# A change to a kernel

A Trainium2 kernel in Tile for eight cores. Each change is traced through the code before it is run; then its result is given, and at the end why.

## The inputs

From the reference program:

~~~python
D_MODEL = 1024
BATCH = 1
SEQ = 512
DEPTH = 1
CTX_LEN = 256
GRID_W = 64
CHUNK = 64
EPS = 1e-6
GLA_HEADS = 4
GLA_DK = D_MODEL // 2
GLA_DV = D_MODEL
GLA_DK_HEAD = GLA_DK // GLA_HEADS
GLA_DV_HEAD = GLA_DV // GLA_HEADS
GLA_RANK = 16
GLA_TAU = 16.0
MLSTM_HEADS = 4
MLSTM_DK = D_MODEL // 2
MLSTM_DV = D_MODEL
MLSTM_DK_HEAD = MLSTM_DK // MLSTM_HEADS
MLSTM_DV_HEAD = MLSTM_DV // MLSTM_HEADS
MLSTM_CONV = 3
D_FF = -(-8 * D_MODEL // (3 * 256)) * 256
IN_SIZES = (GLA_DK, GLA_DK, GLA_DV, GLA_DV, 2 * GLA_RANK,
            MLSTM_DK, MLSTM_DK, MLSTM_DV, MLSTM_DV, 4 * MLSTM_HEADS,
            2 * D_MODEL)
N_IN = sum(IN_SIZES)
kernel_name = 'hybrid_gla_mlstm_prefix_dit_block'
_first_inputs = setup_float32
_narrow_inputs = setup_float32
~~~

The reference program's inputs, by name, type and shape, before any split over the cores:

~~~text
x: bfloat16 [1, 512, 1024]
c: bfloat16 [1, 1024]
ctx: bfloat16 [1, 256, 1024]
c_ctx: bfloat16 [1024]
w_ada: bfloat16 [1, 1024, 6144]
b_ada: bfloat16 [1, 6144]
norm1_g: bfloat16 [1, 1024]
w_in: bfloat16 [1, 1024, 8240]
gla_w_up: bfloat16 [1, 2, 16, 512]
gla_b_dec: bfloat16 [1, 2, 512]
gla_norm_g: bfloat16 [1, 1024]
mlstm_conv_w: bfloat16 [1, 3, 1024]
mlstm_conv_b: bfloat16 [1, 1024]
mlstm_b_gate: bfloat16 [1, 4, 4]
mlstm_norm_g: bfloat16 [1, 1024]
w_br_gla: bfloat16 [1, 1024, 1024]
w_br_mlstm: bfloat16 [1, 1024, 1024]
w_out: bfloat16 [1, 1024, 1024]
norm2_g: bfloat16 [1, 1024]
w_ffn_in: bfloat16 [1, 1024, 5632]
w_ffn_out: bfloat16 [1, 2816, 1024]
final_g: bfloat16 [1024]
~~~

## The kernel

This version passes the check below. Parts that the changes do not touch are left out, as marked.

~~~python
from concourse import mybir, bass
from concourse.masks import make_identity
from concourse.replica_groups import get_hbm_peer
BF = mybir.dt.bfloat16
F32 = mybir.dt.float32
U16 = mybir.dt.uint16
I32 = mybir.dt.int32
NWARM = 10
ALU = mybir.AluOpType
ACT = mybir.ActivationFunctionType
AX = mybir.AxisListType
G8 = [list(range(8))]
ALL8 = ("core_a", "core_b", "hbm")
EPS = 1e-6
ISQ = 128.0 ** -0.5
def input_shard_spec():
    return {
        "c": (None, ALL8),
        "c_ctx": (ALL8,),
        "w_ada": (None, ALL8, None),
        "w_br_gla": (None, None, "hbm"),
        "w_br_mlstm": (None, None, "hbm"),
        "w_out": (None, "hbm", None),
        "w_ffn_out": (None, "hbm", None),
    }
def kernel(tc, ins, outs):
    nc = tc.nc
    v, s, g, pe, sp = nc.vector, nc.scalar, nc.gpsimd, nc.tensor, nc.sync
    def after(a, b, why="order"):
        a = getattr(a, "ins", a)
        b = getattr(b, "ins", b)
        tc.add_manual_dep(a, b.name, mybir.DependencyInfo(mybir.DependencyClass.Sync, mybir.DependencyReason.DATA), reason=why)
    with tc.sbuf_pool(name="sb", bufs=1) as P, tc.psum_pool(name="ps", bufs=8) as PS:
        def bank(dt=F32, shape=None):
            return PS.tile(shape or ([128, 512] if dt == F32 else [128, 1024]), dt, name="bank", tag="bank")
        cc2 = P.tile([128, 2], BF, name="cc2")
        sp.dma_start(out=cc2[:, 0:1], in_=ins["c"].rearrange("o p -> p o"))
        s.dma_start(out=cc2[:, 1:2], in_=ins["c_ctx"].rearrange("(p o) -> p o", o=1))
        bigA = P.tile([128, 22528], BF, name="bigA", tag="bigA")
        bigB = P.tile([128, 12544], BF, name="bigB", tag="bigB")
# ... lines 41 to 49 left out
        wrm = P.tile([128, 512], BF, name="wrm")
        v.memset(wrm[:], 0.0)
        vec = P.tile([128, 128], BF, name="vec")
        v.memset(vec[:], 0.0)
        epsz = P.tile([128, 1], F32, name="epsz")
        v.memset(epsz[:], EPS)
        dum = P.tile([128, 8], F32, name="dum")
        v.memset(dum[:], 1.0)
        s.activation(dum[:, 6:7], dum[:, 7:8], ACT.Tanh)
        ident = P.tile([128, 128], BF, name="ident")
# ... lines 60 to 62 left out
        vec2 = P.tile([64, 128], BF, name="vec2")
        v.memset(vec2[:], 0.0)
        wupf = P.tile([33, 2, 512], BF, name="wupf")
# ... lines 66 to 71 left out
        bgt = P.tile([128, 16], BF, name="bgt")
        s.dma_start(out=bgt[:], in_=ins["mlstm_b_gate"][0:1].rearrange("o a h -> o (a h)").to_broadcast([128, 16]))
        wup = P.tile([33, 256], BF, name="wup")
        onesb = P.tile([128, 128], BF, name="onesb")
        v.memset(onesb[:], 1.0)
        def warm(b_, n):
            for _ in range(n):
                pe.matmul(b_[:], lhsT=wrm[:, 0:128], rhs=wrm[:], start=True, stop=True)
        pw0 = bank()
        warm(pw0, NWARM)
        th2 = P.tile([128, 2], F32, name="th2")
        s.activation(th2[:], cc2[:], ACT.Tanh, scale=0.5)
        sc2 = P.tile([128, 2], BF, name="sc2")
# ... lines 85 to 90 left out
        modA = P.tile([128, 32], F32, name="modA")
        i_modA = v.tensor_copy(modA[:], pm[:, 0:32])
        agA = P.tile([128, 8, 32], F32, name="agA")
# ... lines 94 to 97 left out
        def late(d_):
            after(d_, i_modA)
            return d_
# ... lines 101 to 108 left out
        adb = P.tile([128, 4096], BF, name="adb")
        late(sp.dma_start(out=adb[:], in_=ins["w_ada"][0, :, 2048:6144]))
        wg = P.tile([128, 8, 1024], BF, name="wg")
        late(sp.dma_start(out=wg[:, :, 0:512], in_=win[:, :, bass.ds(typ * 512 + 6192, 512)]))
        late(sp.dma_start(out=wg[:, :, 512:1024], in_=win[:, :, bass.ds(typ * 512 + 7216, 512)]))
        wbr = P.tile([128, 16, 512], BF, name="wbr")
        late(sp.dma_start(out=wbr[:, 0:8, :], in_=ins["w_br_gla"][0].rearrange("(k p) n -> p k n", p=128)))
        late(sp.dma_start(out=wbr[:, 8:16, :], in_=ins["w_br_mlstm"][0].rearrange("(k p) n -> p k n", p=128)))
        wo = P.tile([128, 4, 1024], BF, name="wo")
        late(sp.dma_start(out=wo[:], in_=ins["w_out"][0].rearrange("(k p) n -> p k n", p=128)))
        xres = P.tile([128, 1024], BF, name="xres")
        late(sp.dma_start(out=xres[:], in_=ins["x"][0, bass.ds(hd * 128, 128), :]))
        fing = P.tile([128, 512], BF, name="fing")
        late(sp.dma_start(out=fing[:], in_=ins["final_g"].rearrange("(o d) -> o d", o=1)[:, bass.ds(typ * 512, 512)].to_broadcast([128, 512])))
        def rsqrt(pool, out, in_, n, tag):
            w_ = in_.shape[-1]
            xm = pool.tile([128, w_], F32, name="xm" + tag)
            tm = pool.tile([128, w_], F32, name="tm" + tag)
            v.tensor_scalar(out=xm[:], in0=in_, scalar1=1.0 / n, scalar2=EPS, op0=ALU.mult, op1=ALU.add)
            v.tensor_scalar(out=out.bitcast(I32), in0=xm[:].bitcast(I32), scalar1=-0.5, scalar2=1597463007.0, op0=ALU.mult, op1=ALU.add)
            for _ in range(2):
                v.tensor_tensor(out=tm[:], in0=out, in1=out, op=ALU.mult)
                v.scalar_tensor_tensor(out=tm[:], in0=tm[:], scalar=-0.5, in1=xm[:], op0=ALU.mult, op1=ALU.mult)
                v.scalar_tensor_tensor(out=out, in0=tm[:], scalar=1.5, in1=out, op0=ALU.add, op1=ALU.mult)
        uT = bigB[:, 6400:12544].rearrange("p (k t) -> p k t", k=8)
        scr = bigB[:, 6400:12544].rearrange("p (a d) -> p a d", a=6)
        junk = P.tile([128, 1024], BF, name="junk")
        junk2 = P.tile([128, 1024], BF, name="junk2")
        ssq = P.tile([128, 6], F32, name="ssq")
        rst = P.tile([128, 6], F32, name="rst")
        dgx = P.tile([128, 6, 128], BF, name="dgx")
        vecT = P.tile([128, 128], F32, name="vecT")
        mod1 = P.tile([128, 16, 2], F32, name="mod1")
        scl = P.tile([128, 8, 2], F32, name="scl")
        def norm1(colmajor):
            def squares(pr):
                a = 2 * pr
                s.activation(scr[:, a, :], xt[:, a, :], ACT.Square, accum_out=ssq[:, a:a + 1])
                v.scalar_tensor_tensor(out=scr[:, a + 1, :], in0=xt[:, a + 1, :], scalar=1.0, in1=xt[:, a + 1, :], op0=ALU.mult, op1=ALU.mult, accum_out=ssq[:, a + 1:a + 2])
            def scales(pr):
                a = 2 * pr
                s.activation(rst[:, a:a + 2], ssq[:, a:a + 2], ACT.Sqrt, scale=1.0 / 1024, bias=epsz[:])
                v.reciprocal(out=rst[:, a:a + 2], in_=rst[:, a:a + 2])
                for a2 in range(2):
                    v.tensor_scalar(out=dgx[:, a + a2, :], in0=ident[:], scalar1=rst[:, a + a2:a + a2 + 1], scalar2=None, op0=ALU.mult)
            squares(0)
            squares(1)
            scales(0)
            squares(2)
            scales(1)
            pv = bank(BF)
            pe.transpose(pv[:, 0:128], vec[:], ident[:])
            v.tensor_copy(vecT[:], pv[:, 0:128])
            v.tensor_reduce(out=mod1[:].rearrange("p a b -> p (a b)"), in_=agA[:].rearrange("p r f -> p f r"), axis=AX.X, op=ALU.add)
            v.tensor_tensor(out=mod1[:], in0=mod1[:], in1=vecT[:, 0:16, None].to_broadcast([128, 16, 2]), op=ALU.add)
            v.scalar_tensor_tensor(out=scl[:], in0=mod1[:, 8:16, :], scalar=1.0, in1=vecT[:, 48:56, None].to_broadcast([128, 8, 2]), op0=ALU.add, op1=ALU.mult)
            scales(2)
            for ci in (1, 0):
                nt = 2 if ci else 4
                for dt in range(8):
                    if ci == 0 or dt % 2 == 0:
                        pt = bank()
                    b0 = 256 * (dt % 2) if ci else 0
                    for a2 in range(nt):
                        t_ = a2 if ci else 2 + a2
                        pe.matmul(pt[:, b0 + a2 * 128:b0 + a2 * 128 + 128], lhsT=xt[:, t_, dt * 128:dt * 128 + 128], rhs=dgx[:, t_, :], start=True, stop=True)
                    o = uT[:, dt, 0:256] if ci else uT[:, dt, 256:768]
                    i_ = pt[:, b0:b0 + nt * 128]
                    if colmajor and ci == 0:
                        i_ = i_.rearrange("p (r w) -> p w r", r=8)
                        o = o.rearrange("p (w r) -> p w r", r=8)
                    if dt % 2 == 0:
                        v.tensor_scalar(out=o, in0=i_, scalar1=scl[:, dt, ci:ci + 1], scalar2=mod1[:, dt, ci:ci + 1], op0=ALU.mult, op1=ALU.add)
                    else:
                        i_n = s.activation(o, i_, ACT.Identity, scale=scl[:, dt, ci:ci + 1], bias=mod1[:, dt, ci:ci + 1])
            return i_n
        uB = P.tile([128, 8, 128], BF, name="uB")
        wfi = P.tile([128, 8, 2816], BF, name="wfi", tag="bigA")
        wfin = ins["w_ffn_in"][0].rearrange("(k p) n -> p k n", p=128)
        def load_wfi(q0, w_):
            a = sp.dma_start(out=wfi[:, :, q0:q0 + w_], in_=wfin[:, :, bass.ds(typ * 1408 + q0, w_)])
            b = sp.dma_start(out=wfi[:, :, 1408 + q0:1408 + q0 + w_], in_=wfin[:, :, bass.ds(typ * 1408 + 2816 + q0, w_)])
            return a, b
        for q0, w_ in ((0, 512), (512, 512)):
            load_wfi(q0, w_)
        wfo = None
        vT2 = P.tile([128, 64], F32, name="vT2")
        def vectors2():
            pv2 = bank(BF)
            pe.transpose(pv2[:, 0:64], vec2[:], ident[0:64, 0:64])
            v.tensor_copy(vT2[:], pv2[:, 0:64])
        def triangles(Q):
            U = Q.tile([128, 128], BF, name="U")
            L = Q.tile([128, 128], BF, name="L")
            g.affine_select(out=U[:], in_=onesb[:], pattern=[[1, 128]], compare_op=ALU.is_ge, fill=0.0, base=0, channel_multiplier=-1)
            g.affine_select(out=L[:], in_=onesb[:], pattern=[[-1, 128]], compare_op=ALU.is_ge, fill=0.0, base=0, channel_multiplier=1)
            return U, L
        sendy = P.tile([128, 8, 256], BF, name="sendy")
        recvy = P.tile([128, 8, 256], BF, name="recvy")
        def gate_proj():
            for vh in range(2):
                po = bank()
                for k in range(8):
                    pe.matmul(po[:], lhsT=wA[:, k, 544 + 128 * vh:544 + 128 * vh + 128], rhs=uT[:, k, 256:768], start=k == 0, stop=k == 7)
                yield vh, po
        gt = P.tile([128, 2, 512], BF, name="gt")
        modB = P.tile([128, 32], F32, name="modB")
        def gate_mm(b):
            pg = bank()
            for nb in range(4):
                for k in range(8):
                    pe.matmul(pg[:, 128 * nb:128 * nb + 128], lhsT=wg[:, k, 512 * b + 128 * nb:512 * b + 128 * nb + 128], rhs=uB[:, k, :], start=k == 0, stop=k == 7)
            return pg
        def gate_fin(b, pg, prev=None):
            a_ = s.activation(gt[:, b, :], pg[:], ACT.Tanh, scale=0.5)
            if prev is not None:
                after(a_, prev)
        def branch_gate(b):
            gate_fin(b, gate_mm(b))
        def mod_rest():
            pm2 = bank()
            for j in range(32):
                pe.matmul(pm2[:, j:j + 1], lhsT=adb[:, 128 * j:128 * j + 128], rhs=sc2[:, 0:1], start=True, stop=True)
            return pm2
        with tc.If(typ == 1) as cmp:
            with tc.sbuf_pool(name="mls", bufs=1) as Q:
                CS = ISQ
                qp = Q.tile([128, 514], BF, name="qp")
                kpl = Q.tile([128, 514], BF, name="kpl")
                kpc = Q.tile([128, 258], BF, name="kpc")
                kT = Q.tile([128, 768], BF, name="kT")
                qT = Q.tile([128, 512], BF, name="qT")
                vS = Q.tile([128, 6, 258], BF, name="vS")
                sg = Q.tile([128, 2, 512], BF, name="sg")
                thg = Q.tile([128, 2, 512], BF, name="thg")
                onesf = Q.tile([128, 128], F32, name="onesf")
                Uf = Q.tile([128, 2, 128], F32, name="Uf")
                idf = Q.tile([128, 128], F32, name="idf")
                mbig = Q.tile([128, 2, 128], BF, name="mbig")
                selrb = Q.tile([6, 6, 128], BF, name="selrb")
                mp = Q.tile([128, 2, 7], F32, name="mp")
                i_n = norm1(True)
                U, L = triangles(Q)
                g.memset(onesf[:], 1.0)
                for d in range(2):
                    g.tensor_copy(Uf[:, d, :], (U, L)[d][:])
                g.tensor_copy(idf[:], ident[:])
                for t_, n_ in ((qp, 514), (kpl, 514), (kpc, 258)):
                    g.memset(t_[:, 0:1], 0.0)
                    g.memset(t_[:, n_ - 1:n_], 0.0)
                g.memset(vS[:, :, 256:257], 1.0)
                g.memset(mp[:], 0.0)
                after(s.activation(dum[:, 1:2], epsz[:], ACT.Softplus, scale=-1.0), i_n)
                pgt = bank()
                for j in range(6):
                    for k in range(8):
                        pe.matmul(pgt[:, 16 * j:16 * j + 16], lhsT=uT[:, k, 128 * j:128 * j + 128], rhs=wA[:, k, 512:528], start=k == 0, stop=k == 7)
                ordr = ([0, 1, 2, 3, 4, 5], [1, 0, 5, 4, 3, 2])
                pgv = pgt[:, 0:96].rearrange("p (j a h) -> p j a h", a=4, h=4)[:, :, :, bass.ds(hd, 1)].rearrange("p j a o -> p j (a o)")
                bgh = Q.tile([128, 4], F32, name="bgh")
                v.tensor_copy(bgh[:], bgt[:].rearrange("p (a h) -> p a h", h=4)[:, :, bass.ds(hd, 1)].rearrange("p a o -> p (a o)"))
                gh = Q.tile([128, 6, 4], F32, name="gh")
                v.tensor_tensor(out=gh[:], in0=pgv, in1=bgh[:, None, :].to_broadcast([128, 6, 4]), op=ALU.add)
                gif = Q.tile([128, 2, 2, 6], F32, name="gif")
                v.tensor_copy(gif[:, :, 0, :], gh[:, :, 0:2].rearrange("p k c -> p c k"))
                v.tensor_copy(gif[:, :, 1, 0:2], gh[:, 1::-1, 2:4].rearrange("p k c -> p c k"))
                v.tensor_copy(gif[:, :, 1, 2:6], gh[:, 5:1:-1, 2:4].rearrange("p k c -> p c k"))
                lf = Q.tile([128, 2, 6], F32, name="lf")
                s.activation(lf[:], gif[:, 1], ACT.Softplus, scale=-1.0)
                s.activation(dum[:, 5:6], lf[:, 0, 0:1], ACT.Exp, scale=0.0)
                def values(j, on_vector=False):
                    pvv = bank()
                    for k in range(8):
                        pe.matmul(pvv[:, 0:256], lhsT=uT[:, k, 128 * j:128 * j + 128], rhs=wA[:, k, 256:512], start=k == 0, stop=k == 7)
                    (v.tensor_copy if on_vector else s.copy)(vS[:, j, 0:256], pvv[:, 0:256])
                values(0)
                values(1)
                pb = bank()
                for d in range(2):
                    pe.matmul(pb[:, 6 * d:6 * d + 6], lhsT=Uf[:, d, :], rhs=lf[:, d, :], start=True, stop=True)
                pe.matmul(pb[:, 12:24], lhsT=onesf[:], rhs=lf[:].rearrange("p a b -> p (a b)"), start=True, stop=True)
                bt = Q.tile([128, 2, 2, 6], F32, name="bt")
                v.tensor_scalar(out=bt[:].rearrange("p a b c -> p (a b c)"), in0=pb[:, 0:24], scalar1=-1.0, scalar2=None, op0=ALU.mult)
                acol = Q.tile([128, 2, 6], F32, name="acol")
                v.tensor_tensor(out=acol[:], in0=gif[:, 0], in1=bt[:, 0], op=ALU.subtract)
                pk2 = bank()
                for k in range(8):
                    pe.matmul(pk2[:, 0:256], lhsT=wA[:, k, 0:128], rhs=uT[:, k, 0:256], start=k == 0, stop=k == 7)
                s.copy(kpc[:, 1:257], pk2[:, 0:256])
                pr_ = bank()
                for d in range(2):
                    pe.transpose(pr_[0:6, 128 * d:128 * d + 128], acol[:, d, :], idf[:])
                ar = Q.tile([6, 2, 128], F32, name="ar")
                v.tensor_copy(ar[:].rearrange("p a b -> p (a b)"), pr_[0:6, 0:256])
                cm = Q.tile([6, 2, 128], F32, name="cm")
                v.tensor_tensor_scan(out=cm[:, 0, :], data0=ar[:, 0, :], data1=ar[:, 0, :], initial=-3.0e38, op0=ALU.max, op1=ALU.max)
                v.tensor_tensor_scan(out=cm[:, 1, ::-1], data0=ar[:, 1, ::-1], data1=ar[:, 1, ::-1], initial=-3.0e38, op0=ALU.max, op1=ALU.max)
                amx = Q.tile([6, 2, 6], F32, name="amx")
                v.tensor_tensor(out=amx[:, 0, :], in0=idf[0:6, 0:6], in1=cm[:, 0, 127:128].to_broadcast([6, 6]), op=ALU.mult)
                v.tensor_tensor(out=amx[:, 1, :], in0=idf[0:6, 0:6], in1=cm[:, 1, 0:1].to_broadcast([6, 6]), op=ALU.mult)
                vectors2()
                tap = Q.tile([128, 8], F32, name="tap")
                for t in range(2):
                    g.tensor_copy(tap[:, 3 * t:3 * t + 3], vT2[:, 24:48].rearrange("p (t a) -> p t a", a=8)[:, :, bass.ds(hd + 4 * t, 1)].rearrange("p t o -> p (t o)"))
                    g.tensor_copy(tap[:, 6 + t:7 + t], vT2[:, bass.ds(hd + 48 + 4 * t, 1)])
                dgc = Q.tile([128, 6, 128], BF, name="dgc")
                for i in range(6):
                    g.tensor_scalar(out=dgc[:, i, :], in0=ident[:], scalar1=tap[:, i:i + 1], scalar2=None, op0=ALU.mult)
                uTc = uT[:, :, 256:768].rearrange("p k (w r) -> p k r w", r=8)
                for r in range(2):
                    g.tensor_copy(uB[:, :, 64 * r:64 * r + 64], uTc[:, :, bass.ds(hd * 2 + r, 1), :].rearrange("p k o w -> p k (o w)"))
                for d in range(2):
                    g.tensor_scalar(out=mbig[:, d, :], in0=(U, L)[d][:], scalar1=-1.0e30, scalar2=1.0e30, op0=ALU.mult, op1=ALU.add)
                g.tensor_copy(selrb[:], idf[0:6, 0:6, None].to_broadcast([6, 6, 128]))
                pk = bank()
                for k in range(8):
                    pe.matmul(pk[:], lhsT=wA[:, k, 0:128], rhs=uT[:, k, 256:768], start=k == 0, stop=k == 7)
                s.copy(kpl[:, 1:513], pk[:])
                pa = bank()
                pe.matmul(pa[:, 0:12], lhsT=onesf[0:6, :], rhs=amx[:].rearrange("p a b -> p (a b)"), start=True, stop=True)
                pq = bank()
                for k in range(8):
                    pe.matmul(pq[:], lhsT=wA[:, k, 128:256], rhs=uT[:, k, 256:768], start=k == 0, stop=k == 7)
                s.copy(qp[:, 1:513], pq[:])
                def conv(ci):
                    src, n_, wi, dst = ((kpc, 256, 1, kT[:, 0:256]), (kpl, 512, 1, kT[:, 256:768]), (qp, 512, 0, qT[:]))[ci]
                    pc = bank()
                    for j in range(3):
                        pe.matmul(pc[:, 0:n_], lhsT=dgc[:, 3 * wi + j, :], rhs=src[:, j:j + n_], start=j == 0, stop=j == 2)
                    s.activation(dst, pc[:, 0:n_], ACT.Silu, bias=tap[:, 6 + wi:7 + wi])
                ab = Q.tile([128, 2, 6], F32, name="ab")
                v.tensor_copy(ab[:].rearrange("p a b -> p (a b)"), pa[:, 0:12])
                mp = Q.tile([128, 2, 7], F32, name="mp")
                g.memset(mp[:], 0.0)
                for d in range(2):
                    v.tensor_tensor_scan(out=mp[:, d, 1:7], data0=ab[:, d, :], data1=bt[:, 1, d, :], initial=0.0, op0=ALU.max, op1=ALU.add)
                mx6 = Q.tile([6, 2, 6], F32, name="mx6")
                v.tensor_tensor(out=mx6[:], in0=mp[0:6, :, 0:6], in1=idf[0:6, None, 0:6].to_broadcast([6, 2, 6]), op=ALU.mult)
                m6 = Q.tile([6, 2], F32, name="m6")
                v.tensor_reduce(out=m6[:], in_=mx6[:], axis=AX.X, op=ALU.add)
                Mr = Q.tile([6, 2, 128], F32, name="Mr")
                for d in range(2):
                    v.tensor_scalar(out=Mr[:, d, :], in0=cm[:, d, :], scalar1=m6[:, d:d + 1], scalar2=None, op0=ALU.max)
                wrow = Q.tile([6, 2, 128], F32, name="wrow")
                for d in range(2):
                    v.tensor_scalar(out=wrow[:, d, :], in0=Mr[:, d, :], scalar1=m6[:, d:d + 1], scalar2=None, op0=ALU.subtract)
                wrowb = Q.tile([6, 2, 128], BF, name="wrowb")
                i_w = s.activation(wrowb[:], wrow[:], ACT.Exp, scale=-1.0)
                Mh = Q.tile([6, 2, 2, 128], BF, name="Mh")
                v.tensor_copy(Mh[:, 0], Mr[:])
                v.tensor_tensor(out=Mh[:, 1], in0=Mr[:], in1=Mh[:, 0], op=ALU.subtract)
                mlast = Q.tile([128, 2, 6], F32, name="mlast")
                v.tensor_tensor(out=mlast[:], in0=ab[:], in1=mp[:, :, 0:6], op=ALU.max)
                wkd = Q.tile([128, 2, 2, 6], F32, name="wkd")
                v.tensor_tensor(out=wkd[:, 0], in0=acol[:], in1=mlast[:], op=ALU.subtract)
                v.tensor_tensor(out=wkd[:, 1], in0=mp[:, :, 0:6], in1=mlast[:], op=ALU.subtract)
                s.activation(wkd[:], wkd[:], ACT.Exp)
                v.tensor_scalar(out=wkd[:, 0], in0=wkd[:, 0], scalar1=CS, scalar2=None, op0=ALU.mult)
                after(s.activation(dum[:, 3:4], wkd[:, 1, 0, 0:1], ACT.Silu, scale=0.0), i_w)
                values(2)
                conv(0)
                conv(1)
                conv(2)
                values(5)
                E = [Q.tile([128, 4, 128], BF, name=f"E{d}") for d in range(2)]
                def intra(d):
                    pM = bank()
                    pe.matmul(pM[:], lhsT=ident[:], rhs=mbig[:, d, None, :].to_broadcast([128, 4, 128]), start=True, stop=False)
                    for l in range(4):
                        pos = ordr[d].index(l + 2)
                        pe.matmul(pM[:, 128 * l:128 * l + 128], lhsT=selrb[:, pos, :], rhs=Mh[:, 0, d, :], start=False, stop=False)
                        pe.matmul(pM[:, 128 * l:128 * l + 128], lhsT=selrb[:, pos, :], rhs=Mh[:, 1, d, :], start=False, stop=l == 3)
                    for l in range(4):
                        pos = ordr[d].index(l + 2)
                        s.activation(E[d][:, l, :], pM[:, 128 * l:128 * l + 128], ACT.Exp, scale=-1.0, bias=acol[:, d, pos:pos + 1])
                s.activation(dum[:, 4:5], qT[:, 0:1], ACT.Exp, scale=0.0)
                intra(0)
                pt = bank(BF)
                for j in range(6):
                    pe.transpose(pt[:, 128 * j:128 * j + 128], kT[:, 128 * j:128 * j + 128], ident[:])
                values(3, True)
                intra(1)
                values(4, True)
                pmc = bank()
                for d in range(2):
                    pe.transpose(pmc[:, 6 * d:6 * d + 6], Mr[:, d, :], idf[0:6, 0:6])
                wfl = Q.tile([128, 2, 6], F32, name="wfl")
                pmv = pmc[:, 0:12].rearrange("p (a b) -> p a b", a=2)
                v.scalar_tensor_tensor(out=wfl[:], in0=pmv, scalar=-1.0, in1=bt[:, 0], op0=ALU.mult, op1=ALU.subtract)
                s.activation(wfl[:], wfl[:], ACT.Exp)
                gp = gate_proj()
                hg = Q.tile([128, 2], F32, name="hg")
                g.tensor_scalar(out=hg[:], in0=vT2[:, bass.ds(hd * 2 + 16, 2)], scalar1=0.5, scalar2=None, op0=ALU.mult)
                kw = Q.tile([128, 2, 6, 128], BF, name="kw")
                ptv = pt[:, 0:768].rearrange("p (j c) -> p j c", j=6)
                wk0, wk1 = wkd[:, 0, 0, :], wkd[:, 0, 1, :]
                v.tensor_tensor(out=kw[:, 0, 0:5, :], in0=ptv[:, 0:5, :], in1=wk0[:, 0:5, None].to_broadcast([128, 5, 128]), op=ALU.mult)
                v.tensor_tensor(out=kw[:, 1, 0:2, :], in0=ptv[:, 0:2, :], in1=wk1[:, 1::-1, None].to_broadcast([128, 2, 128]), op=ALU.mult)
                v.tensor_tensor(out=kw[:, 1, 3:6, :], in0=ptv[:, 3:6, :], in1=wk1[:, 4:1:-1, None].to_broadcast([128, 3, 128]), op=ALU.mult)
                Cst = Q.tile([128, 2, 6, 258], BF, name="Cst")
                for i in range(5):
                    for d in range(2):
                        j = ordr[d][i]
                        pkv = bank()
                        pe.matmul(pkv[:, 0:257], lhsT=kw[:, d, j, :], rhs=vS[:, j, 0:257], start=True, stop=True)
                        if i == 0:
                            s.copy(Cst[:, d, 1, 0:257], pkv[:, 0:257])
                        else:
                            v.scalar_tensor_tensor(out=Cst[:, d, i + 1, 0:257], in0=Cst[:, d, i, 0:257], scalar=wkd[:, 1, d, i:i + 1], in1=pkv[:, 0:257], op0=ALU.mult, op1=ALU.add)
                    if i == 0:
                        psn = bank()
                        for l in range(4):
                            pe.matmul(psn[:, 128 * l:128 * l + 128], lhsT=kT[:, 256 + 128 * l:384 + 128 * l], rhs=qT[:, 128 * l:128 * l + 128], start=True, stop=True)
                        W = [Q.tile([128, 4, 128], BF, name=f"W{d}") for d in range(2)]
                        qd = [Q.tile([128, 4, 128], BF, name=f"qd{d}") for d in range(2)]
                        for d in range(2):
                            v.scalar_tensor_tensor(out=W[d][:].rearrange("p a b -> p (a b)"), in0=psn[:], scalar=CS, in1=E[d][:].rearrange("p a b -> p (a b)"), op0=ALU.mult, op1=ALU.mult)
                        for d in range(2):
                            pQ = bank()
                            for l in range(4):
                                pos = ordr[d].index(l + 2)
                                pe.matmul(pQ[:, 128 * l:128 * l + 128], lhsT=selrb[:, pos, :], rhs=wrowb[:, d, :], start=True, stop=True)
                            v.tensor_tensor(out=qd[d][:].rearrange("p a b -> p (a b)"), in0=qT[:], in1=pQ[:], op=ALU.mult)
                    if i in (0, 4):
                        vh, po = next(gp)
                        s.activation(thg[:, vh, :], po[:], ACT.Tanh, scale=0.5)
                        g.tensor_scalar(out=sg[:, vh, :], in0=thg[:, vh, :], scalar1=1.0, scalar2=hg[:, vh:vh + 1], op0=ALU.add, op1=ALU.mult)
                s.activation(dum[:, 2:3], sg[:, 1, 0:1], ACT.Sqrt, scale=0.0, bias=epsz[:])
                so = Q.tile([128, 4], F32, name="so")
                ro = Q.tile([128, 4], F32, name="ro")
                dn = Q.tile([128, 2, 4], F32, name="dn")
                pden = bank()
                for l in range(4):
                    for d in range(2):
                        pos = ordr[d].index(l + 2)
                        c_ = 4 * d + l
                        pe.matmul(pden[:, c_:c_ + 1], lhsT=W[d][:, l, :], rhs=vS[:, 2 + l, 256:257], start=True, stop=False)
                        pe.matmul(pden[:, c_:c_ + 1], lhsT=qd[d][:, l, :], rhs=Cst[:, d, pos, 256:257], start=False, stop=True)
                pnum = []
                for l in range(4):
                    pn = bank()
                    for d in range(2):
                        pos = ordr[d].index(l + 2)
                        pe.matmul(pn[:, 256 * d:256 * d + 256], lhsT=W[d][:, l, :], rhs=vS[:, 2 + l, 0:256], start=True, stop=False)
                        pe.matmul(pn[:, 256 * d:256 * d + 256], lhsT=qd[d][:, l, :], rhs=Cst[:, d, pos, 0:256], start=False, stop=True)
                    pnum.append(pn)
                pgs = [gate_mm(b) for b in range(2)]
                pm2 = mod_rest()
                dnf = dn[:].rearrange("p a b -> p (a b)")
                dr = Q.tile([128, 8], F32, name="dr")
                v.tensor_copy(dr[:], pden[:, 0:8])
                v.scalar_tensor_tensor(out=dnf, in0=dr[:], scalar=-1.0, in1=dr[:], op0=ALU.mult, op1=ALU.max)
                v.tensor_tensor(out=dn[:, 0, :], in0=dn[:, 0, :], in1=wfl[:, 0, 2:6], op=ALU.max)
                v.tensor_tensor(out=dn[:, 1, :], in0=dn[:, 1, :], in1=wfl[:, 1, 5:1:-1], op=ALU.max)
                v.reciprocal(out=dn[:], in_=dn[:])
                h0 = Q.tile([128, 4, 256], F32, name="h0")
                hh = Q.tile([128, 4, 256], BF, name="hh")
                dgo = Q.tile([128, 4, 128], BF, name="dgo")
                for l in range(4):
                    s.activation(h0[:, l, :], pnum[l][:, 0:256], ACT.Copy, scale=dn[:, 0, l:l + 1])
                    v.scalar_tensor_tensor(out=hh[:, l, :], in0=pnum[l][:, 256:512], scalar=dn[:, 1, l:l + 1], in1=h0[:, l, :], op0=ALU.mult, op1=ALU.add)
                    if l % 2 == 0:
                        s.activation(junk[:, 256 * l:256 * l + 256], hh[:, l, :], ACT.Square, accum_out=so[:, l:l + 1])
                    else:
                        v.scalar_tensor_tensor(out=junk2[:, 256 * l:256 * l + 256], in0=hh[:, l, :], scalar=1.0, in1=hh[:, l, :], op0=ALU.mult, op1=ALU.mult, accum_out=so[:, l:l + 1])
                s.activation(ro[:], so[:], ACT.Sqrt, scale=1.0 / 256, bias=epsz[:])
                v.reciprocal(out=ro[:], in_=ro[:])
                for l in range(4):
                    if l % 2 == 0:
                        v.tensor_scalar(out=dgo[:, l, :], in0=ident[:], scalar1=ro[:, l:l + 1], scalar2=None, op0=ALU.mult)
                    else:
                        s.activation(dgo[:, l, :], ident[:], ACT.Copy, scale=ro[:, l:l + 1])
                v.tensor_copy(modB[:], pm2[:, 0:32])
                sv = sendy[:].rearrange("p (a b) (c t) -> p a b c t", b=2, c=2)
                for vh in range(2):
                    pT = bank()
                    for l in range(4):
                        pe.matmul(pT[:, 128 * l:128 * l + 128], lhsT=hh[:, l, 128 * vh:128 * vh + 128], rhs=dgo[:, l, :], start=True, stop=True)
                    for e in range(2):
                        v.tensor_tensor(out=sv[:, 2 * e:2 * e + 2, 0, vh, :].rearrange("p a (e w) -> p a e w", e=2), in0=pT[:].rearrange("p (w a e) -> p a e w", a=4, e=2)[:, 2 * e:2 * e + 2], in1=sg[:, vh, :].rearrange("p (w a e) -> p a e w", a=4, e=2)[:, 2 * e:2 * e + 2], op=ALU.mult)
                        i_s = s.copy(sv[:, 2 * e:2 * e + 2, 1, vh, :], sv[:, 2 * e:2 * e + 2, 0, vh, :])
                for b in range(2):
                    gate_fin(b, pgs[b], i_s)
        with cmp.Else():
            with tc.sbuf_pool(name="gla", bufs=1) as Q:
                kT = Q.tile([128, 768], BF, name="kT")
                qT = Q.tile([128, 512], BF, name="qT")
                vS = Q.tile([128, 6, 256], BF, name="vS")
                sg = Q.tile([128, 2, 512], BF, name="sg")
                thg = Q.tile([128, 2, 512], BF, name="thg")
                lrT = Q.tile([33, 768], BF, name="lrT")
                um = Q.tile([128, 2, 128], U16, name="um")
                sT = [Q.tile([128, 4, 128], BF, name=f"sT{d}") for d in range(2)]
                i_n = norm1(False)
                U, L = triangles(Q)
                tri = []
                for d in range(2):
                    t = Q.tile([128, 130], BF, name=f"tri{d}")
                    M = (U, L)[d]
                    mcol = U[:, 63:64] if d == 0 else L[:, 64:65]
                    g.tensor_tensor(out=t[:, 0:128], in0=M[:], in1=mcol.to_broadcast([128, 128]), op=ALU.subtract)
                    g.tensor_copy(t[:, 128:129], mcol)
                    g.tensor_copy(t[:, 129:130], onesb[:, 0:1])
                    g.tensor_scalar(out=t[:], in0=t[:], scalar1=-0.0625, scalar2=None, op0=ALU.mult)
                    tri.append(t)
                for d in range(2):
                    g.tensor_copy(um[:, d, :], (U, L)[d][:])
                    g.memset(sT[d][:], 0.0)
                g.memset(lrT[32:33, :], 1.0)
                g.tensor_copy(wup[:].rearrange("p (d k) -> p d k", d=2), wupf[:, :, bass.ds(hd * 128, 128)])
                after(s.activation(dum[:, 1:2], epsz[:], ACT.Softplus, scale=-1.0), i_n)
# ... lines 520 to 525 left out
                def values(j):
                    pvv = bank()
                    for k in range(8):
                        pe.matmul(pvv[:, 0:256], lhsT=uT[:, k, 128 * j:128 * j + 128], rhs=wA[:, k, 256:512], start=k == 0, stop=k == 7)
                    s.copy(vS[:, j, 0:256], pvv[:, 0:256])
                values(0)
                values(1)
                gl = Q.tile([128, 6, 256], BF, name="gl")
# ... lines 534 to 542 left out
                e1 = [Q.tile([128, 4, 128], BF, name=f"e1{d}") for d in range(2)]
                eS = [Q.tile([128, 6, 2], F32, name=f"eS{d}") for d in range(2)]
                e2 = [Q.tile([128, 6, 128], BF, name=f"e2{d}") for d in range(2)]
                qd = [Q.tile([128, 512], BF, name=f"qd{d}") for d in range(2)]
                kd = [Q.tile([128, 768], BF, name=f"kd{d}") for d in range(2)]
                CC, TC = 1, 0
# ... lines 549 to 577 left out
                for k in range(8):
                    pe.matmul(pq[:], lhsT=wA[:, k, 128:256], rhs=uT[:, k, 256:768], start=k == 0, stop=k == 7)
                v.tensor_scalar(out=qT[:], in0=pq[:], scalar1=ISQ, scalar2=None, op0=ALU.mult)
                for d in range(2):
                    for hb in range(2):
                        v.tensor_tensor(out=kd[d][:, 384 * hb:384 * hb + 384], in0=kT[:, 384 * hb:384 * hb + 384], in1=e2[d][:, 3 * hb:3 * hb + 3, :].rearrange("p a b -> p (a b)"), op=ALU.mult)
                    v.tensor_tensor(out=qd[d][:], in0=qT[:], in1=e1[d][:].rearrange("p a b -> p (a b)"), op=ALU.mult)
                ordr = ([0, 1, 2, 3, 4, 5], [1, 0, 5, 4, 3, 2])
                gp = gate_proj()
                def out_gate(vh, po):
                    s.activation(thg[:, vh, :], po[:], ACT.Tanh, scale=0.5)
                    v.scalar_tensor_tensor(out=sg[:, vh, :], in0=thg[:, vh, :], scalar=1.0, in1=po[:], op0=ALU.add, op1=ALU.mult)
                og = next(gp)
                kdn = [Q.tile([128, 6, 128], BF, name=f"kdn{d}") for d in range(2)]
                for d in range(2):
# ... lines 593 to 599 left out
                    else:
                        s.copy(kdn[d][:, 0:2, :].rearrange("p a b -> p (a b)"), pt[:, 0:256])
                        s.copy(kdn[d][:, 3:6, :].rearrange("p a b -> p (a b)"), pt[:, 384:768])
                for d in range(2):
                    psn = bank()
                    for l in range(4):
                        pe.matmul(psn[:, 128 * l:128 * l + 128], lhsT=kd[d][:, 256 + 128 * l:384 + 128 * l], rhs=qd[d][:, 128 * l:128 * l + 128], start=True, stop=True)
                    v.copy_predicated(out=sT[d][:], mask=um[:, d, None, :].to_broadcast([128, 4, 128]), data=psn[:].rearrange("p (a b) -> p a b", a=4))
                fac = Q.tile([128, 2, 5], F32, name="fac")
                g.tensor_tensor(out=fac[:, 0, :], in0=eS[0][:, 1:6, CC], in1=eS[0][:, 0:5, TC], op=ALU.mult)
# ... lines 610 to 612 left out
                Rst = Q.tile([128, 2, 5, 256], BF, name="Rst")
                Pst = Q.tile([128, 2, 6, 256], BF, name="Pst")
# ... lines 615 to 631 left out
                so = Q.tile([128, 4], F32, name="so")
                ro = Q.tile([128, 4], F32, name="ro")
                on = Q.tile([128, 4, 256], BF, name="on")
                dgo = Q.tile([128, 4, 128], BF, name="dgo")
                hg = Q.tile([128, 2], F32, name="hg")
                g.tensor_scalar(out=hg[:], in0=vT2[:, bass.ds(hd * 2 + 8, 2)], scalar1=0.5, scalar2=None, op0=ALU.mult)
                for l in range(4):
                    po = bank()
                    pos = (l + 2, ordr[1].index(l + 2))
                    for d in range(2):
                        pe.matmul(po[:, 0:256], lhsT=sT[d][:, l, :], rhs=vS[:, 2 + l, 0:256], start=d == 0, stop=False)
                    for d in range(2):
                        pe.matmul(po[:, 0:256], lhsT=qd[d][:, 128 * l:128 * l + 128], rhs=Pst[:, d, pos[d], :], start=False, stop=d == 1)
                    v.tensor_copy(on[:, l, :], po[:, 0:256])
                    s.activation(junk2[:, 256 * l:256 * l + 256], on[:, l, :], ACT.Square, accum_out=so[:, l:l + 1])
# ... lines 647 to 662 left out
                for vh in range(2):
                    for e in range(2):
                        v.scalar_tensor_tensor(out=sv[:, 2 * e:2 * e + 2, 0, 128 * vh:128 * vh + 128], in0=pTs[vh][:, 256 * e:256 * e + 256].rearrange("p (a t) -> p a t", a=2), scalar=hg[:, vh:vh + 1], in1=sg[:, vh, 256 * e:256 * e + 256].rearrange("p (a t) -> p a t", a=2), op0=ALU.mult, op1=ALU.mult)
                        i_s = s.copy(sv[:, 2 * e:2 * e + 2, 1, 128 * vh:128 * vh + 128], sv[:, 2 * e:2 * e + 2, 0, 128 * vh:128 * vh + 128])
                for e in range(2):
                    after(s.activation(gt[:, 1, 256 * e:256 * e + 256], pg1[:, 256 * e:256 * e + 256], ACT.Tanh, scale=0.5), i_s)
        agB = P.tile([128, 8, 32], F32, name="agB")
# ... lines 670 to 675 left out
        wfo = P.tile([128, 12544], BF, name="wfo", tag="bigB")[:, 0:11264].rearrange("p (k n) -> p k n", k=11)
        wfov = ins["w_ffn_out"][0].rearrange("(k p) n -> p k n", p=128)
        with tc.sbuf_pool(name="ph2", bufs=1) as R:
            mod2 = R.tile([128, 32], F32, name="mod2")
# ... lines 680 to 683 left out
            scl2 = R.tile([128, 8], F32, name="scl2")
            g.tensor_scalar(out=scl2[:], in0=mod2[:, 16:24], scalar1=1.0, scalar2=None, op0=ALU.add)
            g.tensor_tensor(out=scl2[:], in0=scl2[:], in1=vT2[:, 0:8], op=ALU.mult)
            g2l = R.tile([128, 8], F32, name="g2l")
# ... lines 688 to 694 left out
            t0 = R.tile([128, 4, 128], F32, name="t0")
            t1 = R.tile([128, 4, 128], F32, name="t1")
            yT = R.tile([128, 4, 128], BF, name="yT")
# ... lines 698 to 712 left out
            def swap(recv, pieces):
                with tc.collective(replica_groups=G8, shared_outs=[recv[:]], sems=len(pieces), alternate_barrier_sems=True) as cc:
                    for arm in tc.SwitchCoreId([mybir.EngineType.Pool], n=128):
                        peer = get_hbm_peer(arm.pa)
                        for i, (src, dst) in enumerate(pieces):
                            cc.remote_dma(dst, src, remote_sem=cc.sems[i], pid=peer.peer_pid, routing_id=peer.peer_routing_id, dma_engine_mask=peer.peer_dma_mask)
                    for i, (src, dst) in enumerate(pieces):
                        cc.wait_inc(cc.sems[i], 16, acquire=[dst])
            px = [bank(), bank()]
            for i in range(2):
                pe.matmul(px[i][:], lhsT=ident[:], rhs=xres[:, 512 * i:512 * i + 512], start=True, stop=False)
            ex1 = R.tile([128, 8, 128], BF, name="ex1")
            rx1 = R.tile([128, 8, 128], BF, name="rx1")
# ... lines 726 to 736 left out
            def rows(acc, src, stop):
                for blk in range(8):
                    pe.matmul(acc[blk // 4][:, 128 * (blk % 4):128 * (blk % 4) + 128], lhsT=src[:, blk, :], rhs=ident[:], start=False, stop=stop and blk % 4 == 3)
            def keep_warm(src, n):
                pw_ = bank()
                for _ in range(n):
                    pe.matmul(pw_[:], lhsT=wrm[:, 0:128], rhs=src, start=True, stop=True)
            rows(px, ex1, False)
            keep_warm(ex1[:, 4:8, :], 7)
            rows(px, rx1, True)
            sq1 = R.tile([128, 4], F32, name="sq1")
            x1 = R.tile([128, 1024], BF, name="x1")
# ... lines 749 to 757 left out
            dg2 = R.tile([128, 128], BF, name="dg2")
            v.tensor_scalar(out=dg2[:], in0=ident[:], scalar1=sq1[:, 3:4], scalar2=None, op0=ALU.mult)
            u2T = R.tile([128, 8, 128], BF, name="u2T")
# ... lines 761 to 769 left out
            x1l = R.tile([128, 1024], BF, name="x1l")
            after(g.tensor_copy(x1l[:, bass.ds(typ * 512, 512)], x1[:, 0:512]), i_u2)
            g.tensor_copy(x1l[:, bass.ds(512 - typ * 512, 512)], x1[:, 512:1024])
            hT = R.tile([128, 11, 128], BF, name="hT")
            for n0, nn in ((0, 4), (4, 4), (8, 3)):
# ... lines 775 to 785 left out
                sa = R.tile([128, 512], F32, name=f"sa{n0}")
                s.activation(sa[:, 0:128 * nn], pp[0][:, 0:128 * nn], ACT.Silu)
                v.tensor_tensor(out=hT[:, n0:n0 + nn, :].rearrange("p a b -> p (a b)"), in0=sa[:, 0:128 * nn], in1=pp[1][:, 0:128 * nn], op=ALU.mult)
            ex2 = R.tile([128, 8, 128], BF, name="ex2")
            rx2 = R.tile([128, 8, 128], BF, name="rx2")
            px2 = [bank(), bank()]
            for i in range(2):
                pe.matmul(px2[i][:], lhsT=ident[:], rhs=x1l[:, 512 * i:512 * i + 512], start=True, stop=False)
            pws = [bank() for _ in range(4)]
            for n, pair in enumerate(((4, 5), (6, 7), (0, 1), (2, 3))):
# ... lines 796 to 803 left out
            swap(rx2, [(ex2[:, 4 * i:4 * i + 4, :].rearrange("p a b -> p (a b)"), rx2[:, 4 - 4 * i:8 - 4 * i, :].rearrange("p a b -> p (a b)")) for i in (1, 0)])
            rows(px2, ex2, False)
            rows(px2, rx2, True)
            sq2 = R.tile([128, 4], F32, name="sq2")
            for i in (1, 0):
                s.activation(junk[:, 512 * i:512 * i + 512], px2[i][:], ACT.Square, accum_out=sq2[:, i:i + 1])
            xf = R.tile([128, 512], F32, name="xf")
# ... lines 811 to 814 left out
            yo = R.tile([128, 512], BF, name="yo")
            rx3 = R.tile([128, 2, 8, 256], BF, name="rx3")
# ... lines 817 to 828 left out
~~~

## The check

Each version is built for the chip and then run in the instruction-level simulator with its race detector on. The run must end, and the outputs must be finite and agree with the reference within bounds. A version can fail by a data race, a semaphore race, a deadlock, NaN or inf, wrong values, a read of memory that it has not written, or a refusal by the build. The simulator fills memory that was never written with NaN and refuses most reads of bytes that still belong to an earlier tile. Tile gives a tile its slot at its first write; tiles of one tag take their slots in the order in which the code first writes them, while other ready work may be reordered; a deadlock over slots is found when the kernel is built.

## Change 1, to the kernel above

~~~diff
--- before.py
+++ after.py
@@ -245,7 +245,8 @@
                 Uf = Q.tile([128, 2, 128], F32, name="Uf")
                 idf = Q.tile([128, 128], F32, name="idf")
                 mbig = Q.tile([128, 2, 128], BF, name="mbig")
-                selrb = Q.tile([6, 6, 128], BF, name="selrb")
+                selrb = Q.tile([38, 6, 128], BF, name="selrb")
+                Mh = Q.tile([38, 2, 128], BF, name="Mh")
                 mp = Q.tile([128, 2, 7], F32, name="mp")
                 i_n = norm1(True)
                 U, L = triangles(Q)
@@ -319,7 +320,10 @@
                     g.tensor_copy(uB[:, :, 64 * r:64 * r + 64], uTc[:, :, bass.ds(hd * 2 + r, 1), :].rearrange("p k o w -> p k (o w)"))
                 for d in range(2):
                     g.tensor_scalar(out=mbig[:, d, :], in0=(U, L)[d][:], scalar1=-1.0e30, scalar2=1.0e30, op0=ALU.mult, op1=ALU.add)
-                g.tensor_copy(selrb[:], idf[0:6, 0:6, None].to_broadcast([6, 6, 128]))
+                g.memset(selrb[0:32], 0.0)
+                g.memset(Mh[0:32], 0.0)
+                g.tensor_copy(selrb[0:6], idf[0:6, 0:6, None].to_broadcast([6, 6, 128]))
+                g.tensor_copy(selrb[32:38], idf[32:38, 32:38, None].to_broadcast([6, 6, 128]))
                 pk = bank()
                 for k in range(8):
                     pe.matmul(pk[:], lhsT=wA[:, k, 0:128], rhs=uT[:, k, 256:768], start=k == 0, stop=k == 7)
@@ -354,9 +358,8 @@
                     v.tensor_scalar(out=wrow[:, d, :], in0=Mr[:, d, :], scalar1=m6[:, d:d + 1], scalar2=None, op0=ALU.subtract)
                 wrowb = Q.tile([6, 2, 128], BF, name="wrowb")
                 i_w = s.activation(wrowb[:], wrow[:], ACT.Exp, scale=-1.0)
-                Mh = Q.tile([6, 2, 2, 128], BF, name="Mh")
-                v.tensor_copy(Mh[:, 0], Mr[:])
-                v.tensor_tensor(out=Mh[:, 1], in0=Mr[:], in1=Mh[:, 0], op=ALU.subtract)
+                v.tensor_copy(Mh[0:6], Mr[:])
+                v.tensor_tensor(out=Mh[32:38], in0=Mr[:], in1=Mh[0:6], op=ALU.subtract)
                 mlast = Q.tile([128, 2, 6], F32, name="mlast")
                 v.tensor_tensor(out=mlast[:], in0=ab[:], in1=mp[:, :, 0:6], op=ALU.max)
                 wkd = Q.tile([128, 2, 2, 6], F32, name="wkd")
@@ -376,8 +379,7 @@
                     pe.matmul(pM[:], lhsT=ident[:], rhs=mbig[:, d, None, :].to_broadcast([128, 4, 128]), start=True, stop=False)
                     for l in range(4):
                         pos = ordr[d].index(l + 2)
-                        pe.matmul(pM[:, 128 * l:128 * l + 128], lhsT=selrb[:, pos, :], rhs=Mh[:, 0, d, :], start=False, stop=False)
-                        pe.matmul(pM[:, 128 * l:128 * l + 128], lhsT=selrb[:, pos, :], rhs=Mh[:, 1, d, :], start=False, stop=l == 3)
+                        pe.matmul(pM[:, 128 * l:128 * l + 128], lhsT=selrb[:, pos, :], rhs=Mh[:, d, :], start=False, stop=l == 3)
                     for l in range(4):
                         pos = ordr[d].index(l + 2)
                         s.activation(E[d][:, l, :], pM[:, 128 * l:128 * l + 128], ACT.Exp, scale=-1.0, bias=acol[:, d, pos:pos + 1])
@@ -427,8 +429,8 @@
                             pQ = bank()
                             for l in range(4):
                                 pos = ordr[d].index(l + 2)
-                                pe.matmul(pQ[:, 128 * l:128 * l + 128], lhsT=selrb[:, pos, :], rhs=wrowb[:, d, :], start=True, stop=True)
-                            v.tensor_tensor(out=qd[d][:].rearrange("p a b -> p (a b)"), in0=qT[:], in1=pQ[:], op=ALU.mult)
+                                pe.matmul(pQ[:, 128 * l:128 * l + 128], lhsT=selrb[0:6, pos, :], rhs=wrowb[:, d, :], start=True, stop=True)
+                            g.tensor_tensor(out=qd[d][:].rearrange("p a b -> p (a b)"), in0=qT[:], in1=pQ[:], op=ALU.mult)
                     if i in (0, 4):
                         vh, po = next(gp)
                         s.activation(thg[:, vh, :], po[:], ACT.Tanh, scale=0.5)
~~~

### Trace

1. Hunks in order.
 - Hunk 1: `selrb` grows from `[6, 6, 128]` to `[38, 6, 128]` BF, and `Mh` is now declared here as `[38, 2, 128]` BF. Both are in pool `Q` with bufs=1, under their own names.
 - Hunk 2: GpSimd memsets `selrb[0:32]` and `Mh[0:32]`, then copies two 6-row pieces of `idf` into `selrb[0:6]` and `selrb[32:38]`.
 - Hunk 3: the old `Mh` `[6, 2, 2, 128]` is removed. VectorE writes the high part to `Mh[0:6]` and the remainder to `Mh[32:38]`.
 - Hunk 4: in `intra`, two matmuls per `l` into `pM` become one that contracts over 38 partitions.
 - Hunk 5: the `pQ` matmul uses `selrb[0:6, pos, :]`, and the product into `qd[d]` moves from `v.tensor_tensor` to `g.tensor_tensor`. No semaphore, collective or PSUM tag is touched.

2. Space. `selrb` takes 6 x 128 x 2 = 1536 bytes per partition before and after, since row count does not change bytes per partition. The old `Mh` took 2 x 2 x 128 x 2 = 1024 bytes per partition and the new one takes 2 x 128 x 2 = 512. Demand does not grow, so space is no concern.

3. Coverage of `selrb`. Is every one of the 38 rows written before the matmul reads it? `g.memset(selrb[0:32], 0.0)` covers rows 0 to 31, then `g.tensor_copy(selrb[0:6], ...)` overwrites rows 0 to 5, and `g.tensor_copy(selrb[32:38], ...)` covers rows 32 to 37. Together that is 0 to 37 with no gap. The memset and the first copy overlap on rows 0 to 5, a write after a write on one tile; Tile records that dependency from the tile accesses, and the rows lie in the same Q7 core (0 to 15) in both instructions.

4. Values in `selrb`. `g.tensor_copy(idf[:], ident[:])` fills all 128 x 128 entries, so `idf[32:38, 32:38]` is a 6 x 6 identity: partition 32+r holds 1 at column 32+r. With the broadcast, row 32+r is all ones for `pos` = r and zero otherwise. Row r does the same from `idf[0:6, 0:6]`. For `pos` = 2, the first trip of d=0, the columns select rows 2 and 34. For d=1, l=0, `ordr[1].index(2)` is 5, giving rows 5 and 37; l=3 gives `ordr[1].index(5)` = 2. All positions lie in 2 to 5, inside 0 to 5.

5. Coverage of `Mh`. `g.memset(Mh[0:32], 0.0)` writes rows 0 to 31, `v.tensor_copy(Mh[0:6], Mr[:])` rows 0 to 5, and the subtract rows 32 to 37. Rows 6 to 31 stay at 0.0, so they add 0 x 0 and bring in no NaN. The memset on GpSimd and the copy on VectorE touch the same rows; the memset comes first in the code and Tile orders the pair. The old `Mh` line is gone, and no printed line still uses the four-index form `Mh[:, 0, d, :]`.

6. Operands of the subtract. `v.tensor_tensor(out=Mh[32:38], in0=Mr[:], in1=Mh[0:6], op=ALU.subtract)` has inputs `Mr` `[6, 2, 128]` starting at partition 0 and `Mh[0:6]` starting at partition 0. Both SBUF inputs start in the same quadrant, so the two-quadrant condition that the Trainium skill describes for VectorE is not met. The output starts at 32, another quadrant, and its six rows match the inputs' shape. Output row 32+r receives `Mr[r]` minus its bf16 rounding, as before.

7. The accumulation in `intra`. `pM` opens with the 128-row `ident` matmul over all 512 columns with `start=True`. Then for l = 0, 1, 2, 3 one matmul adds `selrb[:, pos, :]` (38 x 128) times `Mh[:, d, :]` (38 x 128) into columns 128l to 128l+127, `stop` at l=3. The sum per element is 1 x hi + 1 x lo + zeros, equal to the two matmuls it replaces. Both operands start at partition 0 and span 38, so they agree in the contraction size. Nothing changes the value that `E[d]` gets.

8. The `pQ` matmul. `wrowb` is `[6, 2, 128]` and `selrb[0:6, pos, :]` is 6 x 128, so K is 6 on both sides; using the full 38 rows would have mismatched. The four writes at 128l fill all 512 columns of `pQ`, each with `start=True, stop=True`. The output is 128 partitions by 512 fp32, one bank.

9. The consumer of `pQ`. The new line is `g.tensor_tensor(out=qd[d][:].rearrange("p a b -> p (a b)"), in0=qT[:], in1=pQ[:], op=ALU.mult)`, where `g` is `nc.gpsimd`. Where does `pQ` live? `pQ = bank()`, and `bank` returns `PS.tile(...)` from `tc.psum_pool(name="ps", bufs=8)`: a PSUM tile. `qT` is an SBUF tile of `Q`, and `qd[d]` is too, so only `in1` is at issue. Under the page on PSUM (Partial Sum Buffer), the Trainium skill states that GpSimd can neither read nor write PSUM, and that a GpSimd operation with a PSUM operand is rejected by the verifier in the compiler back end.

10. Might something route this elsewhere? The call is on `nc.gpsimd` explicitly, not on `nc.any`, so the engine is fixed by the code. Is there an SBUF copy of `pQ` in between? The line before is the `pe.matmul` into `pQ`, and the operand is `pQ[:]` itself. Do other `g.` lines in this branch read PSUM? `uB`, `tap`, `dgc`, `mbig`, `sg` and `hg` read `uT`, `vT2`, `ident`, `U`/`L`, `thg`, all SBUF tiles, with `sg` built from `thg` after ScalarE evacuates `po`. The new line is the sole one among them with a PSUM source.

11. Does the branch condition spare it? The line sits under `with tc.If(typ == 1) as cmp:`, a runtime branch; both arms are emitted into the program, and inside it `if i == 0:` is a Python test that is true once. So the instruction is emitted twice, for d = 0 and d = 1, on every build.

12. Weighing. The selector and `Mh` rearrangement closes on coverage, partitions, shapes and values. The GpSimd read of `pQ` is illegal for that engine, independent of schedule and data, and is met before any simulation starts. The forecast is that the build refuses the kernel at the `qd[d]` product.

Verdict before the run: the build refuses it (chance of passing: 2 in 100).

### Result

The version was refused by the build.

~~~text
ValueError: I-677 (InstTensorTensor): ins[1], tensor 'bank_672', is in PSUM, which the Pool engine (nc.gpsimd) cannot read or write, and the compiler refuses it. Issue this instruction on nc.vector or nc.scalar, or give it a tensor in SBUF
~~~

## Trying a fix

Steps 9 to 11 found this fault: I-677 is the `qd[d]` product on `nc.gpsimd`, and ins[1], `bank_672`, is `pQ[:]` from `bank()`. A repair needs an engine that reads PSUM; `nc.vector` needs no extra tile and leaves the rest of the change intact.

~~~diff
--- before.py
+++ after.py
@@ -431,5 +431,5 @@
                                 pos = ordr[d].index(l + 2)
                                 pe.matmul(pQ[:, 128 * l:128 * l + 128], lhsT=selrb[0:6, pos, :], rhs=wrowb[:, d, :], start=True, stop=True)
-                            g.tensor_tensor(out=qd[d][:].rearrange("p a b -> p (a b)"), in0=qT[:], in1=pQ[:], op=ALU.mult)
+                            v.tensor_tensor(out=qd[d][:].rearrange("p a b -> p (a b)"), in0=qT[:], in1=pQ[:], op=ALU.mult)
                     if i in (0, 4):
                         vh, po = next(gp)
~~~

VectorE may read `pQ` from PSUM, and this is its only PSUM input, as in the passing kernel. The refusal may have hidden a fault in the 38-row part, but rows 0 to 37 of `selrb` and `Mh` are all written, both subtract inputs start at partition 0, and the contraction sizes match. Space does not grow. The remaining risk is small. Chance of passing: 93 in 100.

The patched version passed the check.

The run confirms that the refusal is gone and that the rest of the change, the 38-row `selrb` and `Mh` with one matmul per `l`, passes beside it; the patched version was not run on a chip. The patch cures the fault: VectorE reads the bank and no order is added. It gives up one part of the change, the move of the `qd[d]` product to GpSimd. No other printed line needs the same mending.

## Why change 1 failed

The deciding rule stands in the message and in the Trainium skill's page on PSUM alike: GpSimd cannot read or write PSUM, and an operation with such an operand is refused. No schedule or data enters into it. Before the change the product was issued on `v`, and VectorE may take one tensor input from PSUM; that choice of engine was all that protected the line.

On a chip. The build refuses this version, so no program exists and nothing reaches a chip.

The trace in hindsight. The forecast was right. Step 9 decided it by following `pQ` to `bank()` and so to PSUM; step 10 excluded rerouting, since the call is on `nc.gpsimd` explicitly. The recounts hold: 1536 bytes for `selrb`, 1024 against 512 for `Mh`, rows 0 to 37 covered, `ordr[1].index(2)` = 5 and `ordr[1].index(5)` = 2. Step 11's claim that both arms are emitted leans on the builder; the message confirms only that the instruction was built and checked. What steps 3 to 8 derive about `selrb` and `Mh` is borne out as far as the check goes, because the patched version keeps those lines and passes; that settles nothing about silicon.

To carry over. When a change moves an operation to GpSimd, trace every operand to the pool that allocated it: one PSUM tile, as an input or as the output, is enough for the build to refuse the instruction.
